# A change to a kernel

A Trainium2 kernel in raw Bass for eight cores. Each change is traced through the code before it is run; then its result is given, and at the end why.

## The inputs

From the reference program:

~~~python
D_MODEL = 1024
BATCH = 8
SEQ = 2048
DEPTH = 2
DEC_BATCH = 128
DEC_SEQ = 1
PAST_LEN = 16384
PAGE_SIZE = 128
N_MIXERS = 2
N_LAYERS_A = (DEPTH + 1) // 2
N_LAYERS_B = DEPTH // 2
D_FF = 2816
CONV_A_WIDTH = 31
CONV_B_WIDTH = 3
RMS_EPS = 1e-6
LN_EPS = 1e-5
FFN_RES_WEIGHT = 0.5
kernel_name = "hybrid_conformer_shortconv_decoder_step"
def setup_inputs(seed: int = 0) -> dict:
    key = jax.random.key(seed)
    ks = iter(jax.random.split(key, 32))
    f32 = jnp.float32
    D = D_MODEL
    def nrm(shape, scale):
        return jax.random.normal(next(ks), shape, f32) * scale
    def gain(shape):
        return 1.0 + 0.02 * jax.random.normal(next(ks), shape, f32)
    return {
        "x_prompt": nrm((BATCH, SEQ, D), 1.0),
        "x_sample": nrm((DEC_BATCH, DEC_SEQ, D), 1.0),
        "state_conv_a": nrm((N_LAYERS_A, DEC_BATCH, CONV_A_WIDTH - 1, D), 1.0),
        "state_conv_b": nrm((N_LAYERS_B, DEC_BATCH, CONV_B_WIDTH - 1, D), 1.0),
        "ffn1_norm": gain((DEPTH, D)),
        "ffn1_w_gate": nrm((DEPTH, D, D_FF), D ** -0.5),
        "ffn1_w_up": nrm((DEPTH, D, D_FF), D ** -0.5),
        "ffn1_w_down": nrm((DEPTH, D_FF, D), D_FF ** -0.5),
        "mix_norm": gain((DEPTH, D)),
        "ffn2_norm": gain((DEPTH, D)),
        "ffn2_w_gate": nrm((DEPTH, D, D_FF), D ** -0.5),
        "ffn2_w_up": nrm((DEPTH, D, D_FF), D ** -0.5),
        "ffn2_w_down": nrm((DEPTH, D_FF, D), D_FF ** -0.5),
        "final_norm": gain((D,)),
        "a_w_pw1": nrm((N_LAYERS_A, D, 2 * D), D ** -0.5),
        "a_b_pw1": nrm((N_LAYERS_A, 2 * D), 0.02),
        "a_w_dw": nrm((N_LAYERS_A, CONV_A_WIDTH, D), CONV_A_WIDTH ** -0.5),
        "a_b_dw": nrm((N_LAYERS_A, D), 0.02),
        "a_ln_g": gain((N_LAYERS_A, D)),
        "a_ln_b": nrm((N_LAYERS_A, D), 0.02),
        "a_w_pw2": nrm((N_LAYERS_A, D, D), D ** -0.5),
        "a_b_pw2": nrm((N_LAYERS_A, D), 0.02),
        "b_w_in": nrm((N_LAYERS_B, D, 3 * D), D ** -0.5),
        "b_w_conv": nrm((N_LAYERS_B, CONV_B_WIDTH, D), CONV_B_WIDTH ** -0.5),
        "b_w_out": nrm((N_LAYERS_B, D, D), D ** -0.5),
    }
~~~

## The kernel

This version passes the check below. Parts that the changes do not touch are left out, as marked.

~~~python
import contextlib
import numpy as np
import concourse.bass as bass
import concourse.mybir as mybir
from concourse.bass_utils import run_bass_kernel_spmd
F32 = mybir.dt.float32
BF16 = mybir.dt.bfloat16
U8 = mybir.dt.uint8
I16 = mybir.dt.int16
U32 = mybir.dt.uint32
AF = mybir.ActivationFunctionType
ALU = mybir.AluOpType
AX = mybir.AxisListType
NCORES = 8
D = 1024
DFF = 2816
SEQ = 2048
NSAMP = 16
TT = SEQ + NSAMP
KC = 8
CA_W = 31
CB_W = 3
TILES = [(0, 412), (412, 412), (824, 412), (1236, 412), (1648, 416)]
NT = len(TILES)
LASTP = SEQ - TILES[-1][0]
PW2_NEEDS = [(0,), (1,), (2,), (3,), (3, 4)]
CONV_TILES = [(0, 512), (512, 512), (1024, 512), (1536, 512), (2048, 16)]
FFN_GROUPS = [(0, 6), (6, 8), (14, 8)]
RMS_EPS = 1e-6
LN_EPS = 1e-5
C_FFN1N = (0, 8)
C_MIXN = (16, 24)
C_FFN2N = (32, 40)
C_FINN = 48
C_BPW1 = 56
C_BDW = 72
C_LNG = 80
C_LNB = 88
C_BPW2 = 96
C_WDW = 104
C_WCB = 352
C_ID32 = 376
C_EPS_RMS = 408
C_EPS_LN = 409
NCONST = 416
PH = 4
PW = SEQ // PH
JTAPS = [9, 9, 8, 8]
JOFF = [0, 9, 18, 26]
NTAP = 34
VPAD = 8
VW = VPAD + PW
NG = D // 32
DG_SLOTS = 3
NSLOT = 6
SLOT_ELEMS = 2048
HB_W = 2080
O_X = 0
O_XN = O_X + KC * TT * 4
O_HB = O_XN + KC * TT * 2
O_WR = O_HB + KC * HB_W * 2
O_CONST = O_WR + NSLOT * SLOT_ELEMS * 2
O_WQP = O_CONST + NCONST * 4
O_MASK = O_WQP + NG * NTAP * 4
O_ONES = O_MASK + 64
O_ST = O_ONES + 256
O_RS = O_ST + 4096
O_SQ = O_RS + 4096
O_S = O_SQ + 8192
O_CB = O_S
O_DG = O_CB + 16384
O_SM = O_DG + DG_SLOTS * 4 * 9 * 32 * 2
O_VLAST = O_SM
O_VS = O_VLAST + 1024
O_SA = O_VS + 512
O_SO = O_SA + 3840
O_TS = O_SO + 1920
O_CSB = O_TS + 128
O_QS = O_CSB + 512
O_U = O_S
O_T = O_U + 16384
O_SB = O_T + 8192
ARENA = max(O_SB + 4096, O_QS + 512)
class Prog:
    ENGS = ("pe", "act", "dve", "pool", "sp")
    def __init__(self):
        self.ops = {e: [] for e in self.ENGS}
        self.cnt = {}
        self.waited = {e: {} for e in self.ENGS}
    def tick(self, sem, amount):
        self.cnt[sem] = self.cnt.get(sem, 0) + amount
        return (sem, self.cnt[sem])
    def wait(self, eng, tk):
        if tk is None:
            return
        sem, val = tk
        if self.waited[eng].get(sem, 0) >= val:
            return
        self.waited[eng][sem] = val
        self.ops[eng].append(("wait", sem, val))
    def emit(self, eng, fn, waits=(), sem="auto", amount=1):
        for w in waits:
            self.wait(eng, w)
        if sem == "auto":
            sem = "p_" + eng
        tk = None
        if sem is not None:
            tk = self.tick(sem, amount)
        self.ops[eng].append(("op", fn, (sem, amount) if sem is not None else None))
        return tk
def build_program(stop_after=6):
    nc = bass.Bass("TRN2", target_bir_lowering=False)
    P = Prog()
    def din(name, shape):
        return nc.dram_tensor(name, list(shape), F32, kind="ExternalInput").ap()
    def dout(name, shape):
        return nc.dram_tensor(name, list(shape), F32, kind="ExternalOutput").ap()
# ... lines 118 to 137 left out
    vb = nc.dram_tensor("vb", [D, SEQ], BF16, kind="Internal").ap()
    es = contextlib.ExitStack()
    arena = es.enter_context(nc.sbuf_tensor("arena", [128, ARENA], U8))
    psum = es.enter_context(nc.psum_tensor("ps", [128, 8, 512], F32))
    def view(off, shape, dt):
        isz = 4 if dt in (F32, U32) else 2
        n = int(np.prod(shape))
        v = arena[:, off:off + n * isz].bitcast(dt)
        if len(shape) == 1:
            return v
        if len(shape) == 2:
            return v.rearrange("p (a b) -> p a b", a=shape[0])
        if len(shape) == 3:
            return v.rearrange("p (a b c) -> p a b c", a=shape[0], b=shape[1])
        raise ValueError
    X = view(O_X, [KC, TT], F32)
    XN = view(O_XN, [KC, TT], BF16)
    HB = view(O_HB, [KC, HB_W], BF16)
    WR = view(O_WR, [NSLOT, SLOT_ELEMS], BF16)
    CONST = view(O_CONST, [NCONST], F32)
    ONES = view(O_ONES, [128], BF16)
    ST = view(O_ST, [2, 512], F32)
    RS = view(O_RS, [2, 512], F32)
    SQ = view(O_SQ, [KC, 512], BF16)
    CB = view(O_CB, [KC, 512], F32)
    WQP = view(O_WQP, [NG, NTAP], U32)
    WQP16 = view(O_WQP, [NG * NTAP, 2], BF16)
    WQF = view(O_DG, [NG * NTAP], F32)
    MASK32 = view(O_MASK, [16], U32)
    MASK16 = view(O_MASK, [32], I16)
    DGW = view(O_DG, [DG_SLOTS * 4, 9, 32], BF16)
    DGW32 = view(O_DG, [DG_SLOTS * 4, 9, 16], U32)
    V4 = view(O_HB, [NG, VW], BF16)
    VST = view(O_CB, [4, SEQ], BF16)
    VLAST = view(O_VLAST, [KC, 8, PH], F32)
    VS = view(O_VS, [KC, NSAMP], F32)
    SA = view(O_SA, [2, NSAMP, 30], F32)
    SO = view(O_SO, [NSAMP, 30], F32)
    CSB = view(O_CSB, [KC, NSAMP], F32)
    CBB_S = view(O_QS, [KC, NSAMP], BF16)
    CQ_S = view(O_QS + 256, [KC, NSAMP], BF16)
    UR = view(O_U, [2, SEQ], F32)
    TR = view(O_T, [SEQ], F32)
    US = view(O_SB, [KC, NSAMP], F32)
    TSS = view(O_SB + 512, [KC, NSAMP], F32)
    UBL = view(O_SB + 1024, [KC, 2], F32)
    SBO = view(O_SB + 1088, [KC, NSAMP * 2], F32)
    SBI = view(O_SB + 2112, [KC, NSAMP * 2], F32)
    TAS = view(O_SB + 3136, [NSAMP], F32)
    TBS = view(O_SB + 3200, [NSAMP], F32)
    C4 = view(O_SQ, [2, 512], F32)
    CBB = XN[:, 0:4, 1536:2048]
    CQ = XN[:, 4:8, 1536:2048]
    MV = view(O_SQ + 4096, [2, 512], F32)
    def ccol(c0, n=1):
        return CONST[:, c0:c0 + n]
    class Banks:
        def __init__(self):
            self.free = [[] for _ in range(8)]
            self.rr = 0
            self.srr = 0
        def get(self, n):
            out = []
            for _ in range(n):
                out.append(self.rr)
                self.rr = (self.rr + 1) % 6
            return out
        def stat(self):
            b = 6 + self.srr
            self.srr ^= 1
            return b
        def wait_free(self, b):
            for tk in self.free[b]:
                P.wait("pe", tk)
            self.free[b] = []
        def release(self, b, *tks):
            self.free[b] = [t for t in tks if t is not None]
    PS = Banks()
    def slot_view(slot, shape):
        n = int(np.prod(shape))
        return WR[:, slot, 0:n].rearrange("p (a b) -> p a b", a=shape[0])
    class WRing:
        def __init__(self):
            self.units = []
            self.next_dma = 0
            self.free_slots = [(i, None) for i in range(NSLOT)]
            self.slot_of = {}
            self.load_tk = {}
            self.cursor = 0
        def plan(self, src, shape, tag):
            self.units.append((src, shape, tag))
        def topup(self):
            while self.next_dma < len(self.units) and self.free_slots:
                v = self.next_dma
                slot, ftk = self.free_slots.pop(0)
                src, shape, _ = self.units[v]
                dst = slot_view(slot, shape)
                prio = ld_x[0] if v == 0 else (ld_x[4] if v == 2 else None)
                tk = P.emit("pool", (lambda e, dst=dst, src=src: e.dma_start(out=dst, in_=src)),
                            waits=[ftk, prio], sem="w%d" % slot, amount=16)
                self.load_tk[v] = tk
                self.slot_of[v] = slot
                self.next_dma += 1
        def acquire(self, tag):
            u = self.cursor
            assert self.units[u][2] == tag, (self.units[u][2], tag)
            self.cursor += 1
            self.topup()
            assert u in self.load_tk, "weight ring exhausted (too many units held)"
            return u, slot_view(self.slot_of[u], self.units[u][1]), self.load_tk[u]
        def release(self, u, tk):
            self.free_slots.append((self.slot_of[u], tk))
            self.topup()
    W = WRing()
    ld_x = []
    x_ld = []
    def colblock(wmat, c0, width=256):
        return wmat[:, c0:c0 + width].rearrange("(k p) f -> p k f", p=128)
    def rowblock(wmat, r0, nrows_chunks, c0, width=256):
        return wmat[r0 * 128:(r0 + nrows_chunks) * 128, c0:c0 + width].rearrange("(r p) f -> p r f", p=128)
    def plan_ffn(name, wg, wu, wd):
        for (j0, n) in FFN_GROUPS:
            for jp in range(0, n, 2):
                W.plan(colblock(wg, (j0 + jp) * 128), [KC, 256], name + "g%d" % (j0 + jp))
                W.plan(colblock(wu, (j0 + jp) * 128), [KC, 256], name + "u%d" % (j0 + jp))
            for mp in range(4):
                W.plan(rowblock(wd, j0, n, mp * 256), [n, 256], name + "d%d_%d" % (j0, mp))
# ... lines 265 to 286 left out
    x_tk = [None] * 5
    x_w = {}
    xn_tk = [None] * 5
    st_free = [None, None]
    st_rr = [0]
    rs_free = [None]
    sq_free = [None]
    out_tks = []
    def st_next():
        s = st_rr[0]
        st_rr[0] ^= 1
        return s
    c_tk = P.emit("sp", lambda e: e.dma_start(out=CONST, in_=consts), sem="ld_c", amount=16)
    xsrc = xT.rearrange("(c p) t -> p c t", p=128)
    for ti, (t0, w) in enumerate(TILES):
        x_tk[ti] = P.emit("sp", (lambda e, t0=t0, w=w: e.dma_start(out=X[:, :, t0:t0 + w], in_=xsrc[:, :, t0:t0 + w])),
                          sem="ld_x%d" % ti, amount=16)
# ... lines 304 to 306 left out
    ones_tk = P.emit("dve", lambda e: e.memset(ONES, 1.0))
    P.wait("act", c_tk)
    P.wait("dve", c_tk)
    P.wait("pool", c_tk)
    P.wait("pe", ones_tk)
    class Norm:
        def __init__(self, gcol, final=False):
            self.gcol = gcol
            self.final = final
            self.stat = {}
            self.sq = {}
            self.sqbuf = {}
            self.alt_sq = False
            self.override = {}
        def part1a(self, ti):
            t0, w = TILES[ti]
            if ti in self.override:
                ob = self.override[ti]
                a1 = P.emit("act", (lambda e, t0=t0, w=w, ob=ob: e.activation(out=ob[:, :, 0:w], in_=X[:, :, t0:t0 + w], func=AF.Square)),
                            waits=[x_tk[ti]])
                self.sqbuf[ti] = ob
                self.sq[ti] = a1
                return
            if self.alt_sq:
                a1 = P.emit("act", (lambda e, t0=t0, w=w: e.activation(out=HB[:, :, 1536:1536 + w], in_=X[:, :, t0:t0 + w], func=AF.Square)),
                            waits=[x_tk[ti], sq_free[0]])
            else:
                a1 = P.emit("act", (lambda e, t0=t0, w=w: e.activation(out=SQ[:, :, 0:w], in_=X[:, :, t0:t0 + w], func=AF.Square)),
                            waits=[x_tk[ti], sq_free[0], sq_guard[0]])
            self.sqbuf[ti] = HB[:, :, 1536:2048] if self.alt_sq else SQ
            self.sq[ti] = a1
        def part1b(self, ti):
            t0, w = TILES[ti]
            a1 = self.sq.pop(ti)
            bank = PS.stat()
            PS.wait_free(bank)
            P.wait("pe", a1)
            p1 = None
            sqb = self.sqbuf.pop(ti)
            for c in range(KC):
                p1 = P.emit("pe", (lambda e, c=c, w=w, bank=bank, sqb=sqb: e.matmul(psum[:, bank, 0:w], ONES, sqb[:, c, 0:w],
                                                                                     start=(c == 0), stop=(c == KC - 1))),
                            sem="auto" if c == KC - 1 else None)
            sq_free[0] = p1
            self.stat[ti] = (bank, p1)
        def part1(self, ti):
            self.part1a(ti)
            self.part1b(ti)
        def part2(self, ti):
            t0, w = TILES[ti]
            bank, p1 = self.stat.pop(ti)
            gcol = self.gcol
            a2 = P.emit("act", (lambda e, w=w, bank=bank: e.activation(out=RS[:, 0, 0:w], in_=psum[:, bank, 0:w], func=AF.Ln,
                                                                         scale=1.0 / D, bias=ccol(C_EPS_RMS))),
                        waits=[p1, rs_free[0]])
            PS.release(bank, a2)
            P.wait("act", a2)
            d1 = P.emit("act", (lambda e, w=w: e.activation(out=RS[:, 1, 0:w], in_=RS[:, 0, 0:w], func=AF.Exp, scale=-0.5)),
                        waits=[x_tk[ti]])
            P.wait("dve", d1)
            d = None
            dst = X if self.final else XN
            for c in range(KC):
                d = P.emit("dve", (lambda e, c=c, t0=t0, w=w, dst=dst: e.scalar_tensor_tensor(
                    out=dst[:, c, t0:t0 + w], in0=X[:, c, t0:t0 + w], scalar=ccol(gcol + c), in1=RS[:, 1, 0:w],
                    op0=ALU.mult, op1=ALU.mult)))
                if self.final and c % 2 == 1:
                    out_tks.append(P.emit("sp", (lambda e, c=c, t0=t0, w=w: e.dma_start(
                        out=ydst[:, c - 1:c + 1, t0:t0 + w], in_=X[:, c - 1:c + 1, t0:t0 + w])),
                        waits=[d], sem="out", amount=16))
            rs_free[0] = d
            if self.final:
                x_tk[ti] = d
            else:
                xn_tk[ti] = d
        def all(self):
            for ti in range(5):
                self.part1(ti)
                self.part2(ti)
    deferred = []
    sq_guard = [None]
    def flush_deferred():
        if deferred:
            nrm, ti, full = deferred.pop(0)
            if full:
                nrm.part1a(ti)
            nrm.part1b(ti)
            nrm.part2(ti)
    FINAL_ORDER = [0, 1, 2, 3, 4]
    NORMAL_ORDER = [(jj, ti) for jj in range(2) for ti in range(NT)]
    FIRST_ORDER = [(0, 0), (0, 1), (1, 0), (1, 1), (0, 2), (0, 3), (0, 4), (1, 2), (1, 3), (1, 4)]
    def tiled_final_stage(emit_tile, nxt, hooks=None, order=None):
        prev = None
        order = order or FINAL_ORDER
        for idx, ti in enumerate(order):
            emit_tile(ti)
            if nxt is not None and prev is not None:
                nxt.part1a(prev)
            if hooks is not None and idx in hooks:
                hooks[idx]()
            if nxt is not None and prev is not None:
                nxt.part1b(prev)
                nxt.part2(prev)
            prev = ti
        if nxt is not None:
            nxt.part1a(prev)
            deferred.append((nxt, prev, False))
    def ffn(name, nxt):
        last_pe = None
        for gi, (j0, n) in enumerate(FFN_GROUPS):
            h_tk = [None] * 5
            for jp in range(0, n, 2):
# ... lines 419 to 421 left out
                for it_i, (jj, ti) in enumerate(FIRST_ORDER if first else NORMAL_ORDER):
                    if True:
# ... lines 424 to 438 left out
                                start=(k == 0), stop=(k == KC - 1))), sem="auto" if k == KC - 1 else None)
                        s = st_next()
                        a = P.emit("act", (lambda e, s=s, w=w, bg=bg: e.activation(out=ST[:, s, 0:w], in_=psum[:, bg, 0:w], func=AF.Silu)),
                                   waits=[pk, st_free[s]])
                        dd = P.emit("dve", (lambda e, s=s, w=w, bu=bu, hj=hj, t0=t0: e.tensor_tensor(
                            out=HB[:, hj, t0:t0 + w], in0=ST[:, s, 0:w], in1=psum[:, bu, 0:w], op=ALU.mult)), waits=[a])
                        PS.release(bg, a)
                        PS.release(bu, dd)
# ... lines 447 to 450 left out
                            flush_deferred()
                W.release(ug, last_pe)
                W.release(uu, last_pe)
            def down_item(m, ti, wdv, lt):
                nonlocal last_pe
                t0, w = TILES[ti]
                mm = m % 2
                (b,) = PS.get(1)
                PS.wait_free(b)
                P.wait("pe", h_tk[ti])
                P.wait("pe", lt)
                pk = None
                for jj in range(n):
                    pk = P.emit("pe", (lambda e, jj=jj, mm=mm, t0=t0, w=w, b=b, wdv=wdv, n=n: e.matmul(
                        psum[:, b, 0:w], wdv[:, jj, mm * 128:(mm + 1) * 128], HB[:, jj, t0:t0 + w],
                        start=(jj == 0), stop=(jj == n - 1))), sem="auto" if jj == n - 1 else None)
                dd = P.emit("dve", (lambda e, m=m, t0=t0, w=w, b=b: e.scalar_tensor_tensor(
                    out=X[:, m, t0:t0 + w], in0=psum[:, b, 0:w], scalar=0.5, in1=X[:, m, t0:t0 + w],
                    op0=ALU.mult, op1=ALU.add)), waits=[x_w.get((m, ti), x_ld[ti]), pk])
                PS.release(b, dd)
                x_w[(m, ti)] = dd
                x_tk[ti] = dd
                last_pe = pk
            if gi < len(FFN_GROUPS) - 1:
                for mp in range(4):
                    ud, wdv, ltd = W.acquire(name + "d%d_%d" % (j0, mp))
                    for mm in range(2):
                        for ti in range(5):
                            down_item(mp * 2 + mm, ti, wdv, ltd)
                    W.release(ud, last_pe)
            else:
                us = [W.acquire(name + "d%d_%d" % (j0, mp)) for mp in range(4)]
                def tile_fn(ti):
                    for m in range(KC):
                        _, wdv, ltd = us[m // 2]
                        down_item(m, ti, wdv, ltd)
                tiled_final_stage(tile_fn, nxt)
                for (ud, _, _) in us:
                    W.release(ud, last_pe)
        return last_pe
    def mixer_a(prev_pe, nxt):
        ID32 = CONST[:, C_ID32:C_ID32 + 32]
        WDW = CONST[:, C_WDW:C_WDW + KC * CA_W].rearrange("p (c k) -> p c k", c=KC)
# ... lines 494 to 500 left out
        vb_tk = [None] * KC
        def relay_store(c, tk):
            vst_free[c % 4] = P.emit("sp", (lambda e, c=c: e.dma_start(
                out=vb[c * 128:(c + 1) * 128, :], in_=VST[:, c % 4, :])), waits=[tk, zp], sem="vs%d" % c, amount=16)
            vb_tk[c] = vst_free[c % 4]
        def relay_load(c):
            vbc = vb[c * 128:(c + 1) * 128, :].rearrange("(g r) (q t) -> q r g t", g=4, q=PH)
            for q in range(PH):
                rl_tk[c] = P.emit("sp", (lambda e, c=c, q=q: e.dma_start(
                    out=V4[32 * q:32 * q + 32, c * 4:c * 4 + 4, VPAD:VW], in_=vbc[q])),
                    waits=[vb_tk[c]], sem="rl%d" % c, amount=16)
        dg_tk = {}
        dg_free = [wqp_tk] * DG_SLOTS
        def build_taps(i):
            q, c = items[i]
            sl = i % DG_SLOTS
            n = JTAPS[q]
            P.wait("dve", wqp_tk)
            dg_tk[i] = P.emit("dve", (lambda e, q=q, c=c, sl=sl, n=n: e.tensor_tensor(
                out=DGW32[:, sl * 4:sl * 4 + 4, 0:n, :],
                in0=MASK32.unsqueeze(1).unsqueeze(1).broadcast_to([128, 4, n, 16]),
                in1=WQP[:, c * 4:c * 4 + 4, JOFF[q]:JOFF[q] + n].unsqueeze(3).broadcast_to([128, 4, n, 16]),
                op=ALU.bitwise_and)), waits=[dg_free[sl]])
        items = [(ti, c) for ti in range(PH) for c in range(KC)]
        last_pe = None
# ... lines 526 to 529 left out
        def sa_load(c):
            sl = c % 2
            sa_ld[sl] = P.emit("sp", (lambda e, sl=sl, c=c: e.dma_start(
                out=SA[:, sl].rearrange("p s k -> p (s k)"), in_=sA[c * 128:(c + 1) * 128, :])),
                waits=[sa_free[sl]], sem="ld_sa%d" % sl, amount=16)
        def sample_conv(c, vs_tk):
# ... lines 536 to 542 left out
            d2 = P.emit("dve", (lambda e, c=c: e.scalar_tensor_tensor(
                out=TB_s, in0=VS[:, c, :], scalar=WDW[:, c, 30:31], in1=TA_s, op0=ALU.mult, op1=ALU.add)), waits=[vs_tk])
            P.wait("dve", d2)
            cs_tk[0] = P.emit("dve", (lambda e, c=c: e.tensor_scalar(
                out=CSB[:, c, :], in0=TB_s, scalar1=ccol(C_BDW + c), scalar2=None, op0=ALU.add)), waits=[])
            a1 = P.emit("act", (lambda e, sl=sl: e.activation(out=SO[:, :, 0:29], in_=SA[:, sl, :, 1:30], func=AF.Copy)),
                        waits=[d1])
            a2 = P.emit("act", (lambda e, c=c: e.activation(out=SO[:, :, 29], in_=VS[:, c, :], func=AF.Copy)), waits=[vs_tk])
            sa_free[sl] = a1
            o = P.emit("sp", (lambda e, c=c: e.dma_start(out=nas[c * 128:(c + 1) * 128, :],
# ... lines 553 to 582 left out
                            start=(k == 0), stop=(k == KC - 1))), sem="auto" if k == KC - 1 else None)
# ... lines 584 to 617 left out
        NITEM = len(items)
        cx_tk = [None] * 5
        q_free = [None] * 4
        mv_free = [None]
        z_tk = {}
        silu_tk = {}
        def cslot(i):
            s_ = i % 12
            if s_ < 8:
                return CB[:, s_, :]
            return ST[:, s_ - 8, :] if s_ < 10 else C4[:, s_ - 10, :]
        def cpair(i):
            s_ = i % 12
            if s_ < 8:
                return CB[:, s_:s_ + 2, :]
            return ST if s_ == 8 else C4
        def evict(i, b, pk):
            q, c = items[i]
            w8 = [pk]
            if i < 8:
                w8.append(vb_tk[4 + i // 2])
            if i >= 12:
                w8.append(silu_tk[i - 12])
            a = P.emit("act", (lambda e, c=c, b=b, i=i: e.activation(
                out=cslot(i), in_=psum[:, b, :], func=AF.Identity, bias=ccol(C_BDW + c), scale=1.0)), waits=w8)
            PS.release(b, a)
            return a
        def stat_ops(i, cev):
            r = i % 4
            P.emit("pool", (lambda e, r=r, i=i: e.tensor_copy(out=CBB[:, r, :], in_=cslot(i))), waits=[cev, q_free[r]])
            return P.emit("pool", (lambda e, r=r, i=i: e.tensor_tensor(out=CQ[:, r, :], in0=cslot(i), in1=cslot(i), op=ALU.mult)))
# ... lines 649 to 661 left out
                        sem="auto" if (bk == 7 and g == 3) else None)
            q_free[r] = t
            return t
        def chain_mean(w, st_last, banks):
            s1b, s2b = banks
            m1 = P.emit("dve", (lambda e, w=w, s1b=s1b: e.tensor_scalar(out=MV[:, 0, 0:w], in0=psum[:, s1b, 0:w], scalar1=1.0 / D,
                                                                          scalar2=None, op0=ALU.mult)), waits=[st_last, mv_free[0]])
            P.wait("dve", m1)
            m2 = P.emit("dve", (lambda e, w=w: e.tensor_tensor(out=MV[:, 1, 0:w], in0=MV[:, 0, 0:w], in1=MV[:, 0, 0:w], op=ALU.mult)))
            P.wait("dve", m2)
            m3 = P.emit("dve", (lambda e, w=w, s2b=s2b: e.scalar_tensor_tensor(out=MV[:, 1, 0:w], in0=psum[:, s2b, 0:w], scalar=1.0 / D,
                                                                                 in1=MV[:, 1, 0:w], op0=ALU.mult, op1=ALU.subtract)))
            PS.release(s1b, m1)
            PS.release(s2b, m3)
            return m3
        def chain_rstd(w, m3):
            a3 = P.emit("act", (lambda e, w=w: e.activation(out=RS[:, 0, 0:w], in_=MV[:, 1, 0:w], func=AF.Ln, scale=1.0,
                                                            bias=ccol(C_EPS_LN))), waits=[m3, rs_free[0]])
            P.wait("act", a3)
            return P.emit("act", (lambda e, w=w: e.activation(out=RS[:, 1, 0:w], in_=RS[:, 0, 0:w], func=AF.Exp, scale=-0.5)))
        def z_mean(i):
            z_tk[i] = P.emit("dve", (lambda e, i=i: e.tensor_tensor(
                out=cpair(i), in0=cpair(i), in1=MV[:, 0:1, :].broadcast_to([128, 2, 512]), op=ALU.subtract)))
        def z_rstd(i, d3):
            P.wait("dve", d3)
            P.wait("dve", z_tk[i])
            z_tk[i] = P.emit("dve", (lambda e, i=i: e.tensor_tensor(
                out=cpair(i), in0=cpair(i), in1=RS[:, 1:2, :].broadcast_to([128, 2, 512]), op=ALU.mult)))
            mv_free[0] = z_tk[i]
            rs_free[0] = z_tk[i]
        def silu_pair(i):
            for ii in (i, i + 1):
                q, c = items[ii]
                silu_tk[ii] = P.emit("act", (lambda e, ii=ii, q=q, c=c: e.activation(
                    out=XN[:, c, q * PW:(q + 1) * PW], in_=cslot(ii), func=AF.Silu, bias=ccol(C_LNB + c), scale=ccol(C_LNG + c))),
                    waits=[z_tk[i]])
                cx_tk[q] = silu_tk[ii]
        def sample_stats():
            P.emit("pool", lambda e: e.tensor_copy(out=CBB_S, in_=CSB), waits=[cs_tk[0]])
            return P.emit("pool", lambda e: e.tensor_tensor(out=CQ_S, in0=CSB, in1=CSB, op=ALU.mult))
        def sample_mm(tk):
            banks = tuple(PS.get(2))
            P.wait("pe", tk)
            t = None
            for bk, mv in zip(banks, (CBB_S, CQ_S)):
                PS.wait_free(bk)
                for c in range(KC):
                    t = P.emit("pe", (lambda e, c=c, bk=bk, mv=mv: e.matmul(
                        psum[:, bk, 0:NSAMP], ONES, mv[:, c, :], start=(c == 0), stop=(c == KC - 1))),
                        sem="auto" if c == KC - 1 else None)
            return banks, t
        def sample_apply(d3):
            def step(in1, op, w):
                return P.emit("dve", (lambda e, in1=in1, op=op: e.tensor_tensor(out=CSB, in0=CSB, in1=in1, op=op)), waits=w)
            bc = [128, KC, NSAMP]
            z = step(MV[:, 0:1, 0:NSAMP].broadcast_to(bc), ALU.subtract, [d3])
            z = step(RS[:, 1:2, 0:NSAMP].broadcast_to(bc), ALU.mult, [z])
            mv_free[0] = z
            rs_free[0] = z
            z = step(CONST[:, C_LNG:C_LNG + KC].unsqueeze(2).broadcast_to(bc), ALU.mult, [z])
            z = step(CONST[:, C_LNB:C_LNB + KC].unsqueeze(2).broadcast_to(bc), ALU.add, [z])
            cx_tk[4] = P.emit("act", lambda e: e.activation(out=XN[:, :, SEQ:SEQ + NSAMP], in_=CSB, func=AF.Silu), waits=[z])
        us = [W.acquire("pw2_%d" % mp) for mp in range(4)]
        def pw2_item(ti, m):
            nonlocal last_pe
            t0, w = TILES[ti]
            _, w2v, lt = us[m // 2]
            mm = m % 2
            (b,) = PS.get(1)
            PS.wait_free(b)
            for need in PW2_NEEDS[ti]:
                P.wait("pe", cx_tk[need])
            P.wait("pe", lt)
            pk = None
            for k in range(KC):
                pk = P.emit("pe", (lambda e, k=k, mm=mm, t0=t0, w=w, b=b, w2v=w2v: e.matmul(
                    psum[:, b, 0:w], w2v[:, k, mm * 128:(mm + 1) * 128], XN[:, k, t0:t0 + w],
                    start=(k == 0), stop=(k == KC - 1))), sem="auto" if k == KC - 1 else None)
            last_pe = pk
            def update():
                dd = P.emit("dve", (lambda e, m=m, t0=t0, w=w, b=b: e.scalar_tensor_tensor(
                    out=X[:, m, t0:t0 + w], in0=psum[:, b, 0:w], scalar=ccol(C_BPW2 + m), in1=X[:, m, t0:t0 + w],
                    op0=ALU.add, op1=ALU.add)), waits=[x_w.get((m, ti), x_ld[ti]), pk])
                PS.release(b, dd)
                x_w[(m, ti)] = dd
                x_tk[ti] = dd
            return update
        stat_tk = {}
        chain_of = {}
        for sl_ in range(2):
            P.wait("act", st_free[sl_])
        P.wait("act", sq_free[0])
        P.wait("dve", sq_free[0])
        def ln_dve(ti, c):
            i0 = ti * KC
            if c == 2:
                z_mean(i0)
            elif c == 3:
                z_mean(i0 + 2)
                z_rstd(i0, chain_of[ti])
            elif c == 4:
                z_rstd(i0 + 2, None)
            elif c in (5, 7):
                z_mean(i0 + (4 if c == 5 else 6))
            elif c in (6, 8):
                z_rstd(i0 + (4 if c == 6 else 6), None)
        def ln_act(ti, c):
            if c == 2:
                chain_of[ti] = chain_rstd(PW, chain_of[ti])
            elif c in (3, 4, 6, 8):
                silu_pair(ti * KC + {3: 0, 4: 2, 6: 4, 8: 6}[c])
        PW2_AT = {20: 0, 21: 1, 22: 2, 23: 3, 25: 4, 27: 5, 29: 6, 31: 7}
        smp = None
        update0 = None
        for i, (ti, c) in enumerate(items):
# ... lines 777 to 790 left out
                        sem="auto" if last else None)
# ... lines 792 to 818 left out
            if i in PW2_AT:
                update0 = pw2_item(0, PW2_AT[i])
        def tail_step(m):
            if m == 0:
                ln_dve(PH - 2, 8)
                ln_act(PH - 2, 8)
                stat_mm(NITEM - 2, stat_tk[NITEM - 2])
            elif m == 1:
                chain_of[PH - 1] = chain_mean(PW, stat_mm(NITEM - 1, stat_tk[NITEM - 1]), (6, 7))
                ln_act(PH - 1, 2)
            elif m == 2:
                ln_dve(PH - 1, 2)
            else:
                for c_ in {3: (3,), 4: (4,), 5: (5, 6), 6: (7, 8)}.get(m, ()):
                    ln_dve(PH - 1, c_)
                    ln_act(PH - 1, c_)
        def tile_fn(ti):
            if ti == 0:
                update0()
                return
            for m in range(KC):
                pw2_item(ti, m)()
                if ti == 1:
                    tail_step(m)
            if ti == 1:
                st_free[0] = silu_tk[20]
                st_free[1] = silu_tk[21]
                sq_guard[0] = mv_free[0]
        if nxt is not None:
            nxt.alt_sq = True
        tiled_final_stage(tile_fn, nxt)
        if nxt is not None:
            nxt.alt_sq = False
        for (u2, _, _) in us:
            W.release(u2, last_pe)
        return last_pe
    TA_s = view(O_TS, [NSAMP], F32)
    TB_s = view(O_TS + 64, [NSAMP], F32)
    def mixer_b(prev_pe, nxt):
        WCB = CONST[:, C_WCB:C_WCB + KC * CB_W].rearrange("p (c k) -> p c k", c=KC)
# ... lines 859 to 862 left out
        last_pe = None
# ... lines 864 to 871 left out
        def acquire(kind, cp):
            units[kind, cp] = W.acquire("bin%s%d" % (kind, cp))
        def gemm(kind, c, ti):
# ... lines 875 to 879 left out
            P.wait("pe", xn_tk[ti])
            P.wait("pe", lt)
            PS.wait_free(bk)
            pk = None
# ... lines 884 to 886 left out
                    start=(k == 0), stop=(k == KC - 1))), sem="auto" if (k == KC - 1) else None)
            last_pe = pk
            return bk, pk
        def u_stage(c):
# ... lines 891 to 893 left out
            for ti, (t0, w) in enumerate(TILES):
# ... lines 895 to 898 left out
                a = P.emit("act", (lambda e, s=s, w=w, bc=bc: e.activation(out=ST[:, s, 0:w], in_=psum[:, bc, 0:w], func=AF.Copy)),
                           waits=[pkc, st_free[s]])
                PS.release(bc, a)
                du = P.emit("dve", (lambda e, s=s, ub=ub, bh=bh, t0=t0, wp=wp: e.tensor_tensor(
# ... lines 903 to 913 left out
            ubl_tk = P.emit("act", (lambda e, ub=ub, c=c: e.activation(
                out=UBL[:, c, :], in_=UR[:, ub, PW * 3 - 1:SEQ:PW], func=AF.Copy)), waits=[du, sb_tk])
            P.emit("act", (lambda e, c=c: e.activation(out=SBO4[:, c, :, 0], in_=SBI4[:, c, :, 1], func=AF.Copy)),
                   waits=[sb_tk])
# ... lines 918 to 920 left out
        def conv_stage(c, du, dus):
            ub = c % 2
            s1 = P.emit("act", (lambda e, ub=ub, c=c: e.activation(
                out=TR, in_=UR[:, ub, :], func=AF.Copy, scale=WCB[:, c, 2:3])), waits=[du, t_free[0]])
            a_s = P.emit("act", (lambda e, c=c: e.activation(
                out=TAS, in_=US[:, c, :], func=AF.Copy, scale=WCB[:, c, 2:3])),
                waits=[dus, tss_tk[c - 1] if c else None, sb_tk])
            def tap(k, o0, o1, i0):
                return P.emit("dve", (lambda e, ub=ub, c=c, k=k, o0=o0, o1=o1, i0=i0: e.scalar_tensor_tensor(
                    out=TR[:, o0:o1], in0=UR[:, ub, i0:i0 + o1 - o0], scalar=WCB[:, c, k:k + 1], in1=TR[:, o0:o1],
                    op0=ALU.mult, op1=ALU.add)))
# ... lines 932 to 941 left out
            t2 = P.emit("dve", (lambda e, c=c: e.scalar_tensor_tensor(
                out=TBS, in0=SBI4[:, c, :, 1], scalar=WCB[:, c, 1:2], in1=TAS, op0=ALU.mult, op1=ALU.add)), waits=[a_s])
            P.wait("dve", t2)
            tss_tk[c] = P.emit("dve", (lambda e, c=c: e.scalar_tensor_tensor(
                out=TSS[:, c, :], in0=SBI4[:, c, :, 0], scalar=WCB[:, c, 0:1], in1=TBS, op0=ALU.mult, op1=ALU.add)))
        def y_stage(c):
            for ti, (t0, w) in enumerate(TILES):
# ... lines 949 to 951 left out
                yy = P.emit("dve", (lambda e, c=c, t0=t0, wp=wp, bb=bb: e.tensor_tensor(
                    out=HB[:, c, t0:t0 + wp], in0=TR[:, t0:t0 + wp], in1=psum[:, bb, 0:wp], op=ALU.mult)), waits=[pk])
                if ti == NT - 1:
                    t_free[0] = yy
# ... lines 956 to 979 left out
        out_tks.append(P.emit("sp", lambda e: e.dma_start(out=nbs.rearrange("(c p) s -> p c s", p=128), in_=SBO),
                              waits=[sbo_tk], sem="out", amount=16))
        us = [W.acquire("bout%d" % mp) for mp in range(4)]
        def tile_fn(ti):
            nonlocal last_pe
            t0, w = TILES[ti]
            for m in range(KC):
                _, wov, lt = us[m // 2]
                mm = m % 2
                (b,) = PS.get(1)
                PS.wait_free(b)
                P.wait("pe", xn_tk_b[ti])
                P.wait("pe", lt)
                pk = None
                for k in range(KC):
                    pk = P.emit("pe", (lambda e, k=k, mm=mm, t0=t0, w=w, b=b, wov=wov: e.matmul(
                        psum[:, b, 0:w], wov[:, k, mm * 128:(mm + 1) * 128], HB[:, k, t0:t0 + w],
                        start=(k == 0), stop=(k == KC - 1))), sem="auto" if k == KC - 1 else None)
                dd = P.emit("dve", (lambda e, m=m, t0=t0, w=w, b=b: e.tensor_tensor(
                    out=X[:, m, t0:t0 + w], in0=psum[:, b, 0:w], in1=X[:, m, t0:t0 + w], op=ALU.add)),
                    waits=[x_w.get((m, ti), x_ld[ti]), pk])
                PS.release(b, dd)
                x_w[(m, ti)] = dd
                x_tk[ti] = dd
                last_pe = pk
        tiled_final_stage(tile_fn, nxt)
        for (uo, _, _) in us:
            W.release(uo, last_pe)
        return last_pe
    xn_tk_b = [None] * 5
    ydst = yT.rearrange("(c p) t -> p c t", p=128)
    norms = [Norm(C_FFN1N[0]), Norm(C_MIXN[0]), Norm(C_FFN2N[0]), Norm(C_FFN1N[1]), Norm(C_MIXN[1]), Norm(C_FFN2N[1]),
             Norm(C_FINN, final=True)]
    def nx(i):
        return norms[i + 1] if i + 1 <= stop_after else None
    last = None
    for ti_ in (0, 1):
        norms[0].part1(ti_)
        norms[0].part2(ti_)
    norms[0].override = {3: view(O_CB, [KC, 512], BF16), 4: view(O_CB + 8192, [KC, 512], BF16)}
    for ti_ in (2, 3, 4):
        norms[0].part1a(ti_)
        deferred.append((norms[0], ti_, False))
    if stop_after >= 0:
        last = ffn("f10", nx(0))
    if stop_after >= 1:
        last = mixer_a(last, nx(1))
    if stop_after >= 2:
        last = ffn("f20", nx(2))
    if stop_after >= 3:
        last = ffn("f11", nx(3))
    if stop_after >= 4:
        last = mixer_b(last, nx(4))
    if stop_after >= 5:
        last = ffn("f21", nx(5))
    while deferred:
        flush_deferred()
    if stop_after < 6:
        for ti, (t0, w) in enumerate(TILES):
            out_tks.append(P.emit("sp", (lambda e, t0=t0, w=w: e.dma_start(out=ydst[:, :, t0:t0 + w], in_=X[:, :, t0:t0 + w])),
                                  waits=[x_tk[ti]], sem="out", amount=16))
    for sem in ("out", "so"):
        if sem in P.cnt:
# ... lines 1043 to 1045 left out
    sems = {n: es.enter_context(nc.semaphore(n)) for n in sem_names}
# ... lines 1047 to 1070 left out
        def _(e):
            replay("pe", e)
        @block.scalar
        def _(e):
            replay("act", e)
        @block.vector
        def _(e):
            replay("dve", e)
        @block.gpsimd
        def _(e):
            replay("pool", e)
        @block.sync
        def _(e):
            replay("sp", e)
# ... lines 1085 to 1088 left out
    def fm(v):
        return np.asarray(v, f).reshape(KC, 128).T
# ... lines 1091 to 1109 left out
def _pack_taps(inp):
    f = np.float32
    wdw = np.asarray(inp["a_w_dw"][0], f)
    out = np.zeros((PH, 32, NG, NTAP), f)
    for p in range(PH):
        for j in range(JTAPS[p]):
            for q in range(PH):
                k = CA_W - 1 - p - PH * j + q
                if 0 <= k < CA_W:
                    out[q, :, :, JOFF[p] + j] = wdw[k].reshape(NG, 32).T
    return out.reshape(128, NG * NTAP)
def _phases(a):
    return a.reshape(SEQ // PH, PH, D).transpose(1, 0, 2).reshape(SEQ, D)
def _times(a):
    return a.reshape(PH, SEQ // PH, D).transpose(1, 0, 2).reshape(SEQ, D)
_NC_CACHE = {}
# ... lines 1126 to 1177 left out
~~~

## The check

Each version is built for the chip and then run in the instruction-level simulator with its race detector on. The run must end, and the outputs must be finite and agree with the reference within bounds. A version can fail by a data race, a semaphore race, a deadlock, NaN or inf, wrong values, a read of memory that it has not written, or a refusal by the build. The simulator fills memory that was never written with NaN and refuses most reads of bytes that still belong to an earlier tile.

## Change 1, to the kernel above

~~~diff
--- before.py
+++ after.py
@@ -80,7 +80,8 @@
 O_U = O_S
 O_T = O_U + 16384
 O_SB = O_T + 8192
-ARENA = max(O_SB + 4096, O_QS + 512)
+O_ACCB = max(O_SB + 4096, O_QS + 512)
+ARENA = O_ACCB + 1024
 class Prog:
     ENGS = ("pe", "act", "dve", "pool", "sp")
     def __init__(self):
@@ -159,6 +160,10 @@
     ST = view(O_ST, [2, 512], F32)
     RS = view(O_RS, [2, 512], F32)
     SQ = view(O_SQ, [KC, 512], BF16)
+    SQF = view(O_SQ, [4, 512], F32)
+    SQA = view(O_HB + 4 * HB_W * 2, [7, 512], F32)
+    ACCB0 = view(O_HB + 4 * HB_W * 2 + 14336, [512], BF16)
+    ACCB = view(O_ACCB, [512], BF16)
     CB = view(O_CB, [KC, 512], F32)
     WQP = view(O_WQP, [NG, NTAP], U32)
     WQP16 = view(O_WQP, [NG * NTAP, 2], BF16)
@@ -291,6 +296,9 @@
     st_rr = [0]
     rs_free = [None]
     sq_free = [None]
+    sq_guard = [None]
+    acc_free = [None]
+    accb_free = [None]
     out_tks = []
     def st_next():
         s = st_rr[0]
@@ -316,24 +324,43 @@
             self.stat = {}
             self.sq = {}
             self.sqbuf = {}
-            self.alt_sq = False
             self.override = {}
+            self.ring = SQF
+            self.accb = {}
+            self.add_tk = {}
+            self.tail_sq = None
+        def sq_chunk(self, ti, m, tk):
+            t0, w = TILES[ti]
+            split = self.final and ti == NT - 1
+            if split and m >= KC - 2:
+                a = P.emit("act", (lambda e, m=m, t0=t0, w=w: e.activation(
+                    out=HB[:, m, 0:w], in_=X[:, m, t0:t0 + w], func=AF.Square)), waits=[tk])
+                self.tail_sq = a
+                return
+            nr = self.ring.shape[1] - 1
+            buf = self.ring[:, 0 if m == 0 else 1 + (m - 1) % nr, :]
+            last = m == (KC - 3 if split else KC - 1)
+            guard = acc_free[0] if m == 0 else (self.add_tk.get((ti, m - nr)) if m > nr else acc_free[0])
+            a = P.emit("act", (lambda e, m=m, t0=t0, w=w, buf=buf: e.activation(
+                out=buf[:, 0:w], in_=X[:, m, t0:t0 + w], func=AF.Square)), waits=[tk, guard, sq_free[0], sq_guard[0]])
+            self.sq[ti, m] = a
+            if m == 0:
+                return
+            acc = self.ring[:, 0, :]
+            accb = self.accb.get(ti, ACCB)
+            bfree = accb_free[0] if last and accb is ACCB else None
+            self.add_tk[ti, m] = P.emit("pool", (lambda e, w=w, buf=buf, acc=acc, accb=accb, last=last: e.tensor_tensor(
+                out=accb[:, 0:w] if last else acc[:, 0:w], in0=acc[:, 0:w], in1=buf[:, 0:w], op=ALU.add)),
+                waits=[self.sq[ti, 0], a, self.add_tk.get((ti, m - 1)), bfree])
+            if last:
+                acc_free[0] = self.add_tk[ti, m]
+                self.sq[ti] = self.add_tk[ti, m]
         def part1a(self, ti):
             t0, w = TILES[ti]
-            if ti in self.override:
-                ob = self.override[ti]
-                a1 = P.emit("act", (lambda e, t0=t0, w=w, ob=ob: e.activation(out=ob[:, :, 0:w], in_=X[:, :, t0:t0 + w], func=AF.Square)),
-                            waits=[x_tk[ti]])
-                self.sqbuf[ti] = ob
-                self.sq[ti] = a1
-                return
-            if self.alt_sq:
-                a1 = P.emit("act", (lambda e, t0=t0, w=w: e.activation(out=HB[:, :, 1536:1536 + w], in_=X[:, :, t0:t0 + w], func=AF.Square)),
-                            waits=[x_tk[ti], sq_free[0]])
-            else:
-                a1 = P.emit("act", (lambda e, t0=t0, w=w: e.activation(out=SQ[:, :, 0:w], in_=X[:, :, t0:t0 + w], func=AF.Square)),
-                            waits=[x_tk[ti], sq_free[0], sq_guard[0]])
-            self.sqbuf[ti] = HB[:, :, 1536:2048] if self.alt_sq else SQ
+            ob = self.override.get(ti, SQ)
+            a1 = P.emit("act", (lambda e, t0=t0, w=w, ob=ob: e.activation(out=ob[:, :, 0:w], in_=X[:, :, t0:t0 + w], func=AF.Square)),
+                        waits=[x_tk[ti], None if ti in self.override else sq_free[0]])
+            self.sqbuf[ti] = ob
             self.sq[ti] = a1
         def part1b(self, ti):
             t0, w = TILES[ti]
@@ -341,13 +368,23 @@
             bank = PS.stat()
             PS.wait_free(bank)
             P.wait("pe", a1)
+            sqb = self.sqbuf.pop(ti, None)
+            if sqb is not None:
+                cols = [sqb[:, c, 0:w] for c in range(KC)]
+            else:
+                cols = [self.accb.get(ti, ACCB)[:, 0:w]]
+                if self.tail_sq is not None and ti == NT - 1:
+                    P.wait("pe", self.tail_sq)
+                    cols += [HB[:, m, 0:w] for m in (KC - 2, KC - 1)]
             p1 = None
-            sqb = self.sqbuf.pop(ti)
-            for c in range(KC):
-                p1 = P.emit("pe", (lambda e, c=c, w=w, bank=bank, sqb=sqb: e.matmul(psum[:, bank, 0:w], ONES, sqb[:, c, 0:w],
-                                                                                     start=(c == 0), stop=(c == KC - 1))),
-                            sem="auto" if c == KC - 1 else None)
-            sq_free[0] = p1
+            for j, col in enumerate(cols):
+                p1 = P.emit("pe", (lambda e, j=j, w=w, bank=bank, col=col, n=len(cols): e.matmul(
+                    psum[:, bank, 0:w], ONES, col, start=(j == 0), stop=(j == n - 1))),
+                    sem="auto" if j == len(cols) - 1 else None)
+            if sqb is not None:
+                sq_free[0] = p1
+            elif ti not in self.accb:
+                accb_free[0] = p1
             self.stat[ti] = (bank, p1)
         def part1(self, ti):
             self.part1a(ti)
@@ -384,33 +421,25 @@
                 self.part1(ti)
                 self.part2(ti)
     deferred = []
-    sq_guard = [None]
     def flush_deferred():
         if deferred:
-            nrm, ti, full = deferred.pop(0)
-            if full:
-                nrm.part1a(ti)
+            nrm, ti = deferred.pop(0)
             nrm.part1b(ti)
             nrm.part2(ti)
-    FINAL_ORDER = [0, 1, 2, 3, 4]
+    SUM_AT = 4
     NORMAL_ORDER = [(jj, ti) for jj in range(2) for ti in range(NT)]
     FIRST_ORDER = [(0, 0), (0, 1), (1, 0), (1, 1), (0, 2), (0, 3), (0, 4), (1, 2), (1, 3), (1, 4)]
-    def tiled_final_stage(emit_tile, nxt, hooks=None, order=None):
-        prev = None
-        order = order or FINAL_ORDER
-        for idx, ti in enumerate(order):
-            emit_tile(ti)
-            if nxt is not None and prev is not None:
-                nxt.part1a(prev)
-            if hooks is not None and idx in hooks:
-                hooks[idx]()
-            if nxt is not None and prev is not None:
-                nxt.part1b(prev)
+    def tiled_final_stage(emit_item, nxt, first=0):
+        for ti in range(first, NT):
+            prev = ti - 1 if ti > first and nxt is not None else None
+            for m in range(KC):
+                emit_item(ti, m)
+                if m == SUM_AT and prev is not None:
+                    nxt.part1b(prev)
+            if prev is not None:
                 nxt.part2(prev)
-            prev = ti
         if nxt is not None:
-            nxt.part1a(prev)
-            deferred.append((nxt, prev, False))
+            deferred.append((nxt, NT - 1))
     def ffn(name, nxt):
         last_pe = None
         for gi, (j0, n) in enumerate(FFN_GROUPS):
@@ -451,7 +480,7 @@
                             flush_deferred()
                 W.release(ug, last_pe)
                 W.release(uu, last_pe)
-            def down_item(m, ti, wdv, lt):
+            def down_item(m, ti, wdv, lt, sq=None):
                 nonlocal last_pe
                 t0, w = TILES[ti]
                 mm = m % 2
@@ -471,6 +500,8 @@
                 x_w[(m, ti)] = dd
                 x_tk[ti] = dd
                 last_pe = pk
+                if sq is not None:
+                    sq.sq_chunk(ti, m, dd)
             if gi < len(FFN_GROUPS) - 1:
                 for mp in range(4):
                     ud, wdv, ltd = W.acquire(name + "d%d_%d" % (j0, mp))
@@ -480,11 +511,7 @@
                     W.release(ud, last_pe)
             else:
                 us = [W.acquire(name + "d%d_%d" % (j0, mp)) for mp in range(4)]
-                def tile_fn(ti):
-                    for m in range(KC):
-                        _, wdv, ltd = us[m // 2]
-                        down_item(m, ti, wdv, ltd)
-                tiled_final_stage(tile_fn, nxt)
+                tiled_final_stage(lambda ti, m: down_item(m, ti, us[m // 2][1], us[m // 2][2], nxt), nxt)
                 for (ud, _, _) in us:
                     W.release(ud, last_pe)
         return last_pe
@@ -745,6 +772,7 @@
                 PS.release(b, dd)
                 x_w[(m, ti)] = dd
                 x_tk[ti] = dd
+                return dd
             return update
         stat_tk = {}
         chain_of = {}
@@ -819,6 +847,9 @@
             if i in PW2_AT:
                 update0 = pw2_item(0, PW2_AT[i])
         def tail_step(m):
+            if m < 2 and nxt is not None:
+                for mm in range(4 * m, 4 * m + 4):
+                    nxt.sq_chunk(0, mm, x_w[(mm, 0)])
             if m == 0:
                 ln_dve(PH - 2, 8)
                 ln_act(PH - 2, 8)
@@ -832,23 +863,23 @@
                 for c_ in {3: (3,), 4: (4,), 5: (5, 6), 6: (7, 8)}.get(m, ()):
                     ln_dve(PH - 1, c_)
                     ln_act(PH - 1, c_)
-        def tile_fn(ti):
-            if ti == 0:
-                update0()
-                return
-            for m in range(KC):
-                pw2_item(ti, m)()
-                if ti == 1:
-                    tail_step(m)
+        def tail_item(ti, m):
+            dd = pw2_item(ti, m)()
             if ti == 1:
-                st_free[0] = silu_tk[20]
-                st_free[1] = silu_tk[21]
-                sq_guard[0] = mv_free[0]
+                tail_step(m)
+            if nxt is not None:
+                nxt.sq_chunk(ti, m, dd)
+                if ti == 2 and m == 2:
+                    nxt.part1b(0)
+                    nxt.part2(0)
+        update0()
         if nxt is not None:
-            nxt.alt_sq = True
-        tiled_final_stage(tile_fn, nxt)
-        if nxt is not None:
-            nxt.alt_sq = False
+            nxt.ring = SQA
+            nxt.accb = {0: ACCB0}
+        tiled_final_stage(tail_item, nxt, first=1)
+        st_free[0] = silu_tk[20]
+        st_free[1] = silu_tk[21]
+        sq_guard[0] = mv_free[0]
         for (u2, _, _) in us:
             W.release(u2, last_pe)
         return last_pe
@@ -980,29 +1011,30 @@
         out_tks.append(P.emit("sp", lambda e: e.dma_start(out=nbs.rearrange("(c p) s -> p c s", p=128), in_=SBO),
                               waits=[sbo_tk], sem="out", amount=16))
         us = [W.acquire("bout%d" % mp) for mp in range(4)]
-        def tile_fn(ti):
+        def bout_item(ti, m):
             nonlocal last_pe
             t0, w = TILES[ti]
-            for m in range(KC):
-                _, wov, lt = us[m // 2]
-                mm = m % 2
-                (b,) = PS.get(1)
-                PS.wait_free(b)
-                P.wait("pe", xn_tk_b[ti])
-                P.wait("pe", lt)
-                pk = None
-                for k in range(KC):
-                    pk = P.emit("pe", (lambda e, k=k, mm=mm, t0=t0, w=w, b=b, wov=wov: e.matmul(
-                        psum[:, b, 0:w], wov[:, k, mm * 128:(mm + 1) * 128], HB[:, k, t0:t0 + w],
-                        start=(k == 0), stop=(k == KC - 1))), sem="auto" if k == KC - 1 else None)
-                dd = P.emit("dve", (lambda e, m=m, t0=t0, w=w, b=b: e.tensor_tensor(
-                    out=X[:, m, t0:t0 + w], in0=psum[:, b, 0:w], in1=X[:, m, t0:t0 + w], op=ALU.add)),
-                    waits=[x_w.get((m, ti), x_ld[ti]), pk])
-                PS.release(b, dd)
-                x_w[(m, ti)] = dd
-                x_tk[ti] = dd
-                last_pe = pk
-        tiled_final_stage(tile_fn, nxt)
+            _, wov, lt = us[m // 2]
+            mm = m % 2
+            (b,) = PS.get(1)
+            PS.wait_free(b)
+            P.wait("pe", xn_tk_b[ti])
+            P.wait("pe", lt)
+            pk = None
+            for k in range(KC):
+                pk = P.emit("pe", (lambda e, k=k, mm=mm, t0=t0, w=w, b=b, wov=wov: e.matmul(
+                    psum[:, b, 0:w], wov[:, k, mm * 128:(mm + 1) * 128], HB[:, k, t0:t0 + w],
+                    start=(k == 0), stop=(k == KC - 1))), sem="auto" if k == KC - 1 else None)
+            dd = P.emit("dve", (lambda e, m=m, t0=t0, w=w, b=b: e.tensor_tensor(
+                out=X[:, m, t0:t0 + w], in0=psum[:, b, 0:w], in1=X[:, m, t0:t0 + w], op=ALU.add)),
+                waits=[x_w.get((m, ti), x_ld[ti]), pk])
+            PS.release(b, dd)
+            x_w[(m, ti)] = dd
+            x_tk[ti] = dd
+            last_pe = pk
+            if nxt is not None:
+                nxt.sq_chunk(ti, m, dd)
+        tiled_final_stage(bout_item, nxt)
         for (uo, _, _) in us:
             W.release(uo, last_pe)
         return last_pe
@@ -1019,7 +1051,7 @@
     norms[0].override = {3: view(O_CB, [KC, 512], BF16), 4: view(O_CB + 8192, [KC, 512], BF16)}
     for ti_ in (2, 3, 4):
         norms[0].part1a(ti_)
-        deferred.append((norms[0], ti_, False))
+        deferred.append((norms[0], ti_))
     if stop_after >= 0:
         last = ffn("f10", nx(0))
     if stop_after >= 1:
~~~

### Trace

**1. The diff, hunk by hunk.**
- Arena: new `O_ACCB`, ARENA + 1024.
- Views: `SQF` (4 fp32 rows over SQ), `SQA` (7 fp32 rows over HB from byte 16640), `ACCB0` (HB byte 30976), `ACCB`.
- Globals: `sq_guard` moved up; `acc_free` and `accb_free` added.
- `Norm`: new `sq_chunk` (ACT square per chunk, Pool add into row 0 of the ring). `part1a` loses its `alt_sq` branch and `sq_guard`. `part1b` sums one bf16 row, plus two HB rows for the final norm's last tile.
- `tiled_final_stage`: works per item, with `part1b(prev)` at m = 4 and `part2(prev)` after m = 7.
- `ffn` (in its last group) and `mixer_b`: call `sq_chunk` after each update of X.
- `mixer_a`: `tail_step` squares tile 0 in two halves; `tail_item` squares its own tile; the ring is `SQA`, and tile 0's sum goes to `ACCB0`.
- Deferred tuples lose their third field.

**2. Does the arena fit?** O_XN = 66048, O_HB = 99072, O_WR = 132352, O_CONST = 156928, O_WQP = 158592, O_MASK = 162944, O_ONES = 163008, O_ST = 163264, O_RS = 167360, O_SQ = 171456, O_S = 179648. O_DG = 196032, O_SM = 202944, O_VS = 203968, O_SA = 204480, O_SO = 208320, O_TS = 210240, O_CSB = 210368, O_QS = 210880. The old end is 211392 and the new one is 212416. The Trainium skill's SBUF page leaves about 208 KiB after the descriptor scratch, so about 400 bytes remain. `SQA` ends at HB + 30976 and `ACCB0` at HB + 32000, below 33280.

**3. The ring in `ffn` f10 (`SQF`, nr = 3).** Tile 0, m = 0 writes row 0; the guard is None, and `sq_free[0]` holds norms[0]'s last sum. m = 1, 2, 3 write rows 1, 2, 3. m = 4 returns to row 1 and waits for `add_tk[(0,1)]`. m = 7 takes row 1 and waits for the add of 4. The m = 7 add writes `ACCB` and sets `acc_free[0]`. Tile 1, m = 0 waits for that before it rewrites row 0. Each add also waits for the preceding add, so Pool's chain is explicit. This works because tile 0 is wholly emitted before tile 1 begins. `ACCB` is protected by `accb_free[0] = p1`, set by `part1b(prev)` at m = 4, before the next m = 7 add.

**4. Operands.** Pool reads SBUF fp32 and writes SBUF fp32 or bf16, with no PSUM involved. The matmul moving operand is a bf16 row of at most 416 columns. Both are legal. Row 0 has been written by ACT before the first add, which waits for `self.sq[ti, 0]`.

**5. Does `SQA` overwrite V4 while the convolution reads it?** HB bytes from 16640 are V4 chunks 4 to 7. `stat_tk[NITEM - 1]` exists before the tail, so `evict` of item 31 has already been queued on ACT with `pk` in `w8`. Later ACT squares therefore follow the last convolution matmul. The Pool write of `ACCB0` follows such a square through `a`. This suspicion closes on the `pk` wait.

**6. Is the ring also used one tile at a time in the mixer A tail?** `tiled_final_stage(tail_item, nxt, first=1)` first calls `tail_item(1, 0)`:
- `dd = pw2_item(1, 0)()`.
- `tail_step(0)` runs `for mm in range(4 * m, 4 * m + 4)`, that is `sq_chunk(0, 0..3)`. ACT writes rows 0, 1, 2, 3. Pool queues the adds for m = 1, 2, 3, each with `out=acc` = row 0 and `in0=acc`. None is `last`, so `acc_free[0]` is not updated.
- `tail_step(0)` goes on to `ln_dve`, `ln_act` and `stat_mm`.
- `nxt.sq_chunk(1, 0, dd)` follows. With m = 0, `buf = self.ring[:, 0, :]`, the same row 0. Its guard is `acc_free[0]`, which still holds the last add of f10's tile 4.

Tile 0's other half (m = 4 to 7) is emitted only by `tail_step(1)`, inside `tail_item(1, 1)`. Row 0 is thus handed to tile 1 in the middle of tile 0's sum.

**7. Does anything else order that ACT write behind Pool's three adds?** The waits are `[tk, guard, sq_free[0], sq_guard[0]]`.
- `tk` = `dd`, a DVE update emitted before those adds, which waits for PE's `pk` and the older x_w tick.
- The guard is the old f10 tick.
- `sq_free[0]` is norms[0]'s matmul.
- `sq_guard[0]` is None, because it is set only after the stage.

Between them on ACT, `ln_act(PH - 2, 8)` is `silu_pair`, waiting for `z_tk`, a DVE tick. The DVE operations of `ln_dve(PH - 2, 8)` wait for `z_mean`'s DVE result and no Pool add. `stat_mm(NITEM - 2, ...)` is partly left out, but it receives an earlier Pool tick and its PE result is not among this ACT write's waits. ACT and Pool are separate instruction streams ordered only by semaphores. The ACT write of row 0 is therefore unordered against Pool's reads and writes of the same 412 columns for (0,1), (0,2) and (0,3).

**8. What follows if the run goes on?** `sq_chunk(0, 4)` adds tile 0's chunk 4 to a row that may hold X(tile 1, chunk 0) squared or a partial sum written over it. Rows 1 and up collide too: `sq_chunk(0, 7)` uses row 1 + 6 % 6 = 1, and then `sq_chunk(1, 1)` uses row 1, this time behind the fresh `acc_free[0]`. Tile 0's statistics would be wrong and tile 1 would begin from a damaged row 0. The separate `ACCB0` protects only the finished sum, not the running row.

**9. The remaining places.** In `f20`, DVE's writes of HB rows 4 and 5 come at jp = 4, after `xn_tk[4]` was needed; that norm passed through `part1b(4)`, behind all Pool adds. The exact flush line is left out. The final norm writes HB[:, 6..7, 0:416] behind the tile 4 update, whose PE wait follows tiles 0 and 1's reads. `part1b` waits for `tail_sq`, the later of the two squares. Banks 6 and 7 are handed over through `wait_free`; `part1b(0)` comes at ti = 2, m = 2, after `chain_mean`. In `mixer_b`, tiles run strictly one after another, so `SQF` is used as in step 3.

**10. Weighing.** The unordered access to `SQA` row 0 in step 7 is present on every schedule and is met in the middle of the kernel, before any output comparison. The wrong sums of step 8 come from the same interleaving and would show only at the end. The forecast is a report from the race detector: ACT's square of tile 1, chunk 0 against Pool's adds for tile 0.

Verdict before the run: it fails with a data race (chance of passing: 4 in 100).

### Result

The version failed with a data race.

~~~text
RaceCondition: Single-core race (core 0)
WRITE(arena) without proper synchronization with prior op WRITE(arena) which is Pool instruction #156, but this WRITE is only synchronized with Pool instructions through #149.
Prior Instruction I-18415 :  PL TensorTensor out=[dt.float32@arena_set+28928:[[53104, 128], [1, 412]]] in=[dt.float32@arena_set+28928:[[53104, 128], [1, 412]], dt.float32@arena_set+30464:[[53104, 128], [1, 412]]] op=AluOpType.add  update:S[p_pool]++1
Current Instruction I-14998 : ACT Activation out=[dt.float32@arena_set+28928:[[53104, 128], [1, 412]]] in=[dt.float32@arena_set+412:[[53104, 128], [1, 412]], 0, 1, 0] func=ActivationFunctionType.Square  update:S[p_act]++1
~~~

## Trying a fix

Steps 6 and 7. Offset 28928 × 4 is byte 115712, `SQA` row 0; Pool #156 reads 30464, row 3, so it is add (0,3), and ACT's input 412 is tile 1, chunk 0. Tile 0's eight chunks must all be emitted first, so that `acc_free[0]` covers them.

~~~diff
--- before.py
+++ after.py
@@ -848,6 +848,6 @@
                 update0 = pw2_item(0, PW2_AT[i])
         def tail_step(m):
-            if m < 2 and nxt is not None:
-                for mm in range(4 * m, 4 * m + 4):
+            if m == 0 and nxt is not None:
+                for mm in range(KC):
                     nxt.sq_chunk(0, mm, x_w[(mm, 0)])
             if m == 0:
~~~

Tile 0's add of chunk 7 now sets `acc_free[0]` before `sq_chunk(1, 0)` takes its guard, so row 0 and rows 1 to 6 pass on in order. All eight `x_w` ticks exist after `update0()`, and every wait names an earlier emitted tick, so no deadlock cycle arises. No space is added. The remaining risk is a second fault hidden so far in the later norms or in left-out lines; it looks small. Chance of passing: 91 in 100.

The patched version passed the check.

The pass confirms that finishing tile 0 before `sq_chunk(1, 0)` cures the reported race; it was not run on a chip. The patch gives up the split into two halves: all eight squares now precede `silu_pair` of `tail_step(0)` in ACT's stream, the running sum and `ACCB0` stay. "All eight `x_w` ticks exist after `update0()`" rests partly on left-out lines, where the earlier updates are likely called. The code shows no second place to mend.

## Why change 1 failed

A row that holds a running sum may be restarted only behind the add that completes the sum, the last one that reads the row. The rule follows from `acc`, which is `self.ring[:, 0, :]` for every tile, and from `acc_free[0]`, which is set only under `last`. Before the change there was no running row: one ACT instruction squared a whole tile into its own rows, behind `sq_free[0]`, which `part1b` set.

A chip would be harmed (not run): the Trainium skill's overview says engines synchronize only through semaphores. Even in order, tile 1's square would replace tile 0's half-finished sum, and tile 0's later chunks would be added to it.

The trace in hindsight. The forecast was right, by the true cause. Steps 6 and 7 decided it.

Step 8 is false in "Rows 1 and up collide too": `sq_chunk(1, 1)` is guarded by `acc_free[0]`, by then the add (0,7), which is chained behind all tile 0 adds. Its row 0 damage stands; the patched version removes it by emitting all of tile 0 first.

The message confirms step 2's size: 53104 × 4 = 212416. Step 9's f20 flush and step 5's evict order rest on left-out lines, as does `stat_mm` in step 7, though the message bears out that no wait there reached the add (0,3).

To carry over. When a change keeps a running sum in one shared row and interleaves the emission of two tiles, check that every add of the first tile's sum is emitted before the row's restart, and that the guard on the restart names the last of them. A guard on the last add emitted so far orders the accesses, but the unfinished sum is still lost.
